# A change to a kernel

A Trainium2 kernel in raw Bass. Each change is traced through the code before it is run; then its result is given, and at the end why.

## The inputs

From the reference program:

~~~python
D_MODEL = 1024
BATCH = 1
SEQ = 256
DEPTH = 1
RNN_WIDTH = 1024
RNN_BLOCKS = 16
RNN_BLOCK_DIM = RNN_WIDTH // RNN_BLOCKS
CONV_WIDTH = 4
LRU_C = 8.0
N_HEADS = 8
HEAD_DIM = 128
ATTN_WIDTH = N_HEADS * HEAD_DIM
ROPE_DIM = HEAD_DIM // 4
ROPE_THETA = 500000.0
MOBA_BLOCK = 256
MOBA_TOPK = 3
Q_CHUNK = 256
N_EXPERTS = 32
TOP_K = 4
D_EXPERT = 1024
SWIGLU_LIMIT = 7.0
SWIGLU_ALPHA = 1.702
EXPERT_ROWS = 256
EPS = 1e-6
NEG = -1e30
kernel_name = 'hybrid_rglru_moba_moe'
_drawn_inputs = setup_inputs
def setup_inputs(seed: int = 0) -> dict:
    key = jax.random.key(seed)
    ks = jax.random.split(key, 21)
    f32 = jnp.float32
    def nrm(k, shape, scale):
        return jax.random.normal(k, shape, f32) * scale
    in_cols = 2 * RNN_WIDTH + 3 * ATTN_WIDTH + 2 * D_MODEL
    u = jax.random.uniform(ks[9], (DEPTH, RNN_WIDTH), f32, minval=0.9, maxval=0.999)
    s_lam = u ** (1.0 / LRU_C)
    return {
        'x': nrm(ks[0], (BATCH, SEQ, D_MODEL), 1.0),
        'norm_mix_g': 1.0 + nrm(ks[1], (DEPTH, D_MODEL), 0.02),
        'w_in': nrm(ks[2], (DEPTH, D_MODEL, in_cols), D_MODEL ** -0.5),
        'conv_w': nrm(ks[3], (DEPTH, CONV_WIDTH, RNN_WIDTH), CONV_WIDTH ** -0.5),
        'conv_b': nrm(ks[4], (DEPTH, RNN_WIDTH), 0.01),
        'lru_wx': nrm(ks[5], (DEPTH, RNN_BLOCKS, RNN_BLOCK_DIM, RNN_BLOCK_DIM), RNN_BLOCK_DIM ** -0.5),
        'lru_bx': nrm(ks[6], (DEPTH, RNN_WIDTH), 0.01),
        'lru_wa': nrm(ks[7], (DEPTH, RNN_BLOCKS, RNN_BLOCK_DIM, RNN_BLOCK_DIM), RNN_BLOCK_DIM ** -0.5),
        'lru_ba': nrm(ks[8], (DEPTH, RNN_WIDTH), 0.01),
        'lru_a_param': jnp.log(s_lam) - jnp.log1p(-s_lam),
        'w_proj_rnn': nrm(ks[10], (DEPTH, RNN_WIDTH, D_MODEL), RNN_WIDTH ** -0.5),
        'w_proj_attn': nrm(ks[11], (DEPTH, ATTN_WIDTH, D_MODEL), ATTN_WIDTH ** -0.5),
        'w_out': nrm(ks[12], (DEPTH, D_MODEL, D_MODEL), D_MODEL ** -0.5),
        'norm_ffn_g': 1.0 + nrm(ks[13], (DEPTH, D_MODEL), 0.02),
        'router_w': nrm(ks[14], (DEPTH, D_MODEL, N_EXPERTS), D_MODEL ** -0.5),
        'router_b': nrm(ks[15], (DEPTH, N_EXPERTS), 0.01),
        'expert_w_gu': nrm(ks[16], (DEPTH, N_EXPERTS, D_MODEL, 2 * D_EXPERT), D_MODEL ** -0.5),
        'expert_b_gu': nrm(ks[17], (DEPTH, N_EXPERTS, 2 * D_EXPERT), 0.01),
        'expert_w_down': nrm(ks[18], (DEPTH, N_EXPERTS, D_EXPERT, D_MODEL), D_EXPERT ** -0.5),
        'expert_b_down': nrm(ks[19], (DEPTH, N_EXPERTS, D_MODEL), 0.01),
        'norm_final_g': 1.0 + nrm(ks[20], (D_MODEL,), 0.02),
    }
def setup_inputs(seed=0):
    import zlib
    import numpy as np
    out = dict(_drawn_inputs(seed))
    spreads = {}
    factors = {'lru_bx': 21.683,
     'lru_ba': 34.255,
     'expert_b_gu': 8.0,
     'expert_b_down': 8.0,
     'norm_final_g': 8.727,
     'router_b': 2.706}
    for name, (base, spread) in spreads.items():
        noise = np.random.default_rng([zlib.crc32(name.encode()), seed]).standard_normal(out[name].shape)
        drawn = base * np.exp(spread * noise) if base else spread * noise
        out[name] = __import__('jax').numpy.asarray(drawn.astype(out[name].dtype))
    for name, factor in factors.items():
        out[name] = (out[name] * factor).astype(out[name].dtype)
    return out
~~~

## The kernel

This version passes the check below. Parts that the changes do not touch are left out, as marked.

~~~python
from contextlib import ExitStack
import numpy as np
import concourse.bass as bass
from concourse import mybir
D = 1024
T = 256
P = 128
KT = D // P
TT = T // P
H = 8
N_E = 32
TOP_K = 4
SLOTS = 64
PASSES = T // SLOTS
PER_PASS = N_E + 1
HALF = D // 2
EPS = 1e-6
NEG = -1e30
ROPE = 32
LRU_C = 8.0
WARM = 36
LIMIT = 7.0
ALPHA = 1.702
CONV = 4
LAND = 2
STEPS = 22
N_BLK = 20
PIECES = 4
LOW, HIGH = -3.0e38, 3.0e38
V_GMIX, V_CONVW, V_CONVB, V_BX, V_BA, V_AP, V_GFFN, V_GROW, N_VEC = 0, 1, 5, 6, 7, 8, 9, 10, 11
GU_RUN = 2
DN_RUN = 4
def program(nc, x, vecs, rope, w_in, lru_wx, lru_wa, w_proj_rnn, w_proj_attn, w_out,
            router_w, router_b, w_gu, b_gu, w_down, b_down, norm_final_g, out):
    f32, f32r, bf16, i32 = mybir.dt.float32, mybir.dt.float32r, mybir.dt.bfloat16, mybir.dt.int32
    ALU, ACT, AX = mybir.AluOpType, mybir.ActivationFunctionType, mybir.AxisListType
    ds = bass.ds
    SCALE = float(P) ** -0.5
    ctx = ExitStack()
    with ctx:
        def sb(name, shape, dt=f32):
            return ctx.enter_context(nc.sbuf_tensor(name, shape, dt))
        def sem(name):
            return ctx.enter_context(nc.semaphore(name))
        KB = 1024
        slab0 = -(-nc.sbuf_base // 32) * 32
        sb("slab", [P, 204 * KB // 4])
        def at(name, kb, shape, dt=f32):
            return nc.alloc_sbuf_tensor_at(name, shape, dt, offset=slab0 + int(kb * KB))
# ... lines 50 to 77 left out
        dn = [at(f"dn{h}", 64 + 16 * h, [P, DN_RUN, D]) for h in range(2)]
        gfin = at("gfin", 160, [P, D])
        actT = at("actT", 164, [P, 4, P])
        y_sb = at("y_sb", 166, [P, 512])
        g1, l1, act_s = (at(n, 168 + 2 * i, [P, 512]) for i, n in enumerate(("g1", "l1", "act_s")))
        wT = [at(f"wT{i}", 174 + i, [P, T]) for i in range(2)]
        xg = at("xg", 176, [P, 512])
        sel_g = [at(f"sel_g{i}", 178 + i, [P, TT, P]) for i in range(2)]
        sel = [at(f"sel{i}", 180 + i / 4, [P, TT, SLOTS], bf16) for i in range(2)]
        bsel = [at(f"bsel{i}", 180.5 + i / 8, [96, SLOTS], bf16) for i in range(2)]
        actT_last, y_last = at("actT_last", 176, [P, 4, P]), at("y_last", 170, [P, 512])
        y_hold = at("y_hold", 168, [P, 4, HALF])
        squares = at("squares", 184, [P, TT, D], bf16)
        fin = at("fin", 188, [P, TT, D])
        part = [at(f"part{i}", 184 + 4 * i, [P, TT, D], bf16) for i in range(3)]
        bias3 = at("bias3", 196, [96, 2 * D], bf16)
        bdn4, gT4 = at("bdn4", 200, [P, HALF]), at("gT4", 202, [P, T])
        sel0 = at("sel0", 203.25, [P, TT, SLOTS])
        lg, rep = at("lg", 181, [P, TT, 36]), at("rep", 181.5, [P, TT, 36])
        mask, ex = at("mask", 182, [P, TT, N_E]), at("ex", 182.25, [P, TT, N_E])
# ... lines 98 to 110 left out
        stat = sb("stat", [P, 72])
        ss, rstd = stat[:, 0:2], stat[:, 2:4]
        ss2, rstd2 = stat[:, 4:6], stat[:, 6:8]
        ss3, rstd3 = stat[:, 8:10], stat[:, 10:12]
        negm, gsum, rsum = stat[:, 12:14], stat[:, 14:16], stat[:, 16:18]
        mx = stat[:, 18:22].rearrange("p (b t) -> p b t", b=2)
        sm = stat[:, 22:26].rearrange("p (b t) -> p b t", b=2)
        cmax = stat[0:1, 26:27]
        spare = stat[:, 27:28]
        cneg, cpos = stat[:, 32:40], stat[:, 40:48]
        spu = stat[:, 48:56]
        sp2 = stat[:, 56:64]
        ss2p = stat[:, 64:72].rearrange("p (t n) -> p t n", t=TT)
        cnt_i = sb("cnt_i", [1, 1], i32)
        ps = ctx.enter_context(nc.psum_tensor("ps", [P, 8, 512], f32))
        hn_rows = hn[:, :, :].rearrange("q t (k p) -> q t k p", k=KT)
        x_rows = x_sb[:, :, :].rearrange("q t (p k) -> q t k p", k=KT)
        def by_rows(t):
            return t.rearrange("q (j p) -> q j p", j=DN_RUN)
        def by_columns(t):
            return t.rearrange("q (p j) -> q j p", j=DN_RUN)
# ... lines 132 to 137 left out
        dn_landed = [sem(f"dn_landed{h}") for h in range(2)]
# ... lines 139 to 167 left out
        lg_filled, negm_ready, ex_ready, mask_ready, pos_filled, pos_ready = (sem(n) for n in (
            "lg_filled", "negm_ready", "ex_ready", "mask_ready", "pos_filled", "pos_ready"))
        gates_ready, count_ready, gT_filled, gT_ready, y_opened = (sem(n) for n in (
            "gates_ready", "count_ready", "gT_filled", "gT_ready", "y_opened"))
        sel_ready, gathered, xg_ready = sem("sel_ready"), sem("gathered"), sem("xg_ready")
        gu_used, dn_used, gu_read = sem("gu_used"), sem("dn_used"), sem("gu_read")
        wT_filled, wT_ready, glu_ready, sig_ready, t_ready, act_ready = (sem(n) for n in (
            "wT_filled", "wT_ready", "glu_ready", "sig_ready", "t_ready", "act_ready"))
        actT_filled, actT_ready, y_ready = sem("actT_filled"), sem("actT_ready"), sem("y_ready")
        dn_early, added, held = sem("dn_early"), sem("added"), sem("held")
        moe_done, ss3_ready, var3_ready, sd3_ready, fin_ready = (sem(n) for n in (
            "moe_done", "ss3_ready", "var3_ready", "sd3_ready", "fin_ready"))
        w_gu_rows = w_gu.rearrange("l e k n -> (l e k) n")
        w_dn_rows = w_down.rearrange("l e k n -> (l e k) n")
        def most_rows(eng):
            eng.wait_ge(count_ready, 1)
            return eng.value_load(cnt_i[0:1, 0:1], min_val=0, max_val=T)
        def overflow_passes(eng, most, body):
            with eng.If(most > SLOTS):
                with eng.Fori(1, PASSES, 1) as p:
                    body(p)
        block = ctx.enter_context(nc.Block())
        @block.sync
        def _(sp):
# ... lines 192 to 197 left out
            def load_gu(row, par, wait, ms=range(4)):
                src = w_gu_rows[ds(row, D), :].rearrange("(p k) n -> p k n", p=P)
                for m in ms:
                    wait(m)
                    sp.dma_start(gu[par][m][:, :, :], src[:, GU_RUN * m:GU_RUN * m + GU_RUN, :]).then_inc(
                        gu_landed[par][m], 16)
            def load_dn(row, wait, hs=range(2)):
                for h in hs:
                    wait(h)
                    src = w_dn_rows[ds(row + h * HALF, HALF), :].rearrange("(p j) n -> p j n", p=P)
                    sp.dma_start(dn[h][:, :, :], src).then_inc(dn_landed[h], 16)
            for u, src in enumerate(blocks):
                if u >= LAND:
                    sp.wait_ge(lo_ready, PIECES * (u - LAND + 1))
                src = src.rearrange("(k p) n -> p k n", p=P)
                if u == 0:
                    sp.dma_start(land[0][:, :, 0:256], src[:, :, 0:256]).then_inc(first_landed, 16)
                    sp.dma_start(land[0][:, :, 256:512], src[:, :, 256:512]).then_inc(w_landed[0], 16)
                else:
                    sp.dma_start(land[u % LAND][:, :, :], src).then_inc(w_landed[u % LAND], 16)
                if u == 1:
                    for q in range(3):
                        sp.dma_start(b96[32 * q:32 * q + 32, :], b_gu[0]).then_inc(b96_landed, 16)
                    sp.wait_ge(bd_zeroed, 1)
                    for w, bd, landed in ((lru_wx, wx_bd, wx_landed), (lru_wa, wa_bd, wa_landed)):
                        for odd in range(2):
                            src = w[0].rearrange("(j o) i k -> o i j k", o=2)[odd]
                            sp.dma_start(bd[64 * odd:64 * odd + 64, :, 64 * odd:64 * odd + 64], src).then_inc(
                                landed, 16)
                    sp.dma_start(cos_t[:, :], rope[0]).then_inc(rope_landed, 16)
# ... lines 228 to 230 left out
                for i, (z, after) in enumerate(((z_q, 7), (z_k, 9))):
                    if u == after:
                        sp.wait_ge(evicted, 4 + (12, 16)[i])
                        for half in range(2):
                            sp.dma_start(rot[i][16 * half:16 * half + 16, :, :],
                                         z[16 * (1 - half):16 * (1 - half) + 16, :, :]).then_inc(rot_landed[i], 16)
                if u == 17:
                    sp.wait_ge(filled, 29)
# ... lines 239 to 241 left out
                if u == 13:
                    load_dn(0, lambda h: sp.wait_ge(hg_ready, 1), [1])
                if u == 15:
                    load_gu(D, 1, lambda m: sp.wait_ge(s_filled, H), [0])
                if u == 16:
                    load_gu(D, 1, lambda m: sp.wait_ge(filled, 28), [1])
            load_dn(0, lambda h: sp.wait_ge(filled, 36), [0])
            load_gu(D, 1, lambda m: sp.wait_ge(filled, 36), [2])
            load_gu(D, 1, lambda m: sp.wait_ge(mix_ready, 4), [3])
            load_gu(0, 0, lambda m: sp.wait_ge(lo_ready, 76 + 4 * m), [0, 1])
            load_gu(0, 0, lambda m: sp.wait_ge(filled, 40), [2, 3])
            with sp.Fori(1, N_E // 2, 1) as i:
                load_gu(i * (2 * D), 0, lambda m: sp.wait_ge(gu_used, 4 * (2 * i) + (m + 1 - 8)))
                load_dn(i * (2 * D) - D, lambda h: sp.wait_ge(dn_used, 4 * i + (h + 1 - 4)))
                load_gu(i * (2 * D) + D, 1, lambda m: sp.wait_ge(gu_used, 4 * (2 * i) + (m + 1 - 4)))
                load_dn(i * (2 * D), lambda h: sp.wait_ge(dn_used, 4 * i + (h + 1 - 2)))
            most = most_rows(sp)
            load_dn((N_E - 1) * D, lambda h: sp.wait_ge(dn_used, 2 * (N_E - 1) - 1), [0])
            sp.wait_ge(dn_used, 2 * (N_E - 1))
            src = w_dn_rows[(N_E - 1) * D + HALF:N_E * D, :].rearrange("(p j) n -> p j n", p=P)
            sp.dma_start(dn[1][:, 0:2, :], src[:, 0:2, :]).then_inc(dn_early, 16)
            sp.dma_start(dn[1][:, 2:4, :], src[:, 2:4, :]).then_inc(dn_landed[1], 16)
            def again(p):
                with sp.Fori(0, N_E // 2, 1) as i:
                    E, row = p * N_E + 2 * i, i * (2 * D)
                    load_gu(row, 0, lambda m: sp.wait_ge(gu_used, 4 * E + (m + 1 - 8)))
                    load_dn(row, lambda h: sp.wait_ge(dn_used, 2 * E + (h + 1 - 2)))
                    load_gu(row + D, 1, lambda m: sp.wait_ge(gu_used, 4 * E + (m + 1 - 4)))
                    load_dn(row + D, lambda h: sp.wait_ge(dn_used, 2 * E + (h + 1)))
            overflow_passes(sp, most, again)
            sp.wait_ge(fin_ready, 1)
            sp.dma_start(out[0, 0:P, :], fin[:, 0, :]).then_inc(out_landed, 16)
            sp.wait_ge(fin_ready, 3)
            sp.dma_start(out[0, P:2 * P, HALF:D], fin[:, 1, HALF:D]).then_inc(out_landed, 16)
            sp.wait_ge(out_landed, 16 * 3)
        @block.gpsimd
        def _(pool):
            steps = [0]
            def link(ins):
                steps[0] += 1
                ins.then_inc(pool_step, 1)
                pool.wait_ge(pool_step, steps[0])
# ... lines 284 to 314 left out
        def _(pe):
            mm = nc.tensor.matmul
            def keep_clock(bank, n):
                for _ in range(n):
                    mm(ps[:, bank, :], ones[:, :], ones[:, :].unsqueeze(1).to_broadcast([P, 4, P]),
                       start=True, stop=True)
# ... lines 321 to 323 left out
            for t in range(TT):
                pe.wait_ge(xs_ready, t + 1)
                for k in range(KT):
                    last = nc.tensor.transpose(ps[:, 4 + k // 2, (k % 2) * T + t * P:(k % 2) * T + (t + 1) * P],
                                               xs[:, t, k * P:(k + 1) * P], ident[:, :])
                    if t == TT - 1 and k % 2 == 1:
                        last.then_inc(xT_filled, 1)
            def transposed(h, bank, src_hi, src_lo, base=0, first=False):
                for c in range(2):
                    b = (2 * h + c) % PIECES
# ... lines 334 to 370 left out
            def z_halves(first):
                with pe.Fori(0, 2, 1) as it:
                    for h in range(first, first + 4):
                        pe.wait_ge(evicted, 4 * it + (h + 1))
                        transposed(h, h % 4, x_hi, x_lo, base=8 * it, first=h == 0)
# ... lines 376 to 386 left out
            def scores(i):
                if i == 0:
                    pe.wait_ge(rope_done, 2)
                    pe.wait_ge(gates_read, KT)
                if i >= 2:
                    pe.wait_ge(negmax_ready, i - 1)
                q, k = z_q[:, i, :], z_k[:, i, :]
                mm(ps[:, 4 + i % 2, 0:P], q[:, 0:P], k[:, 0:P], start=True, stop=True)
                mm(ps[:, 4 + i % 2, P:384], q[:, P:T], k, start=True, stop=True).then_inc(s_filled, 1)
            def transpose_p(i):
                pe.wait_ge(p_ready, i + 1)
                if i >= 1:
                    pe.wait_ge(pT_ready, i)
                for c in range(3):
                    last = nc.tensor.transpose(ps[:, 6, c * P:(c + 1) * P], s_sb[i % 2][:, c * P:(c + 1) * P],
                                               ident[:, :])
                last.then_inc(pT_filled, 1)
            def times_v(i):
                pe.wait_ge(pT_ready, i + 1)
                if i == 0:
                    pe.wait_ge(evicted, 4 + 20)
                if i >= 1:
                    pe.wait_ge(o_ready, i)
                v0, v1 = (v_sb[:, t, i * P:(i + 1) * P] for t in range(TT))
                o = ps[:, 7, 0:T]
                mm(o[:, 0:P], v0, pT[i % 2][:, 0:P], start=True, stop=True)
                mm(o[:, P:T], v0, pT[i % 2][:, P:T], start=True, stop=False)
                mm(o[:, P:T], v1, pT[i % 2][:, T:384], start=False, stop=True).then_inc(o_filled, 1)
# ... lines 415 to 438 left out
            def transpose_x1(n):
                pe.wait_ge(x1_ready, n + 1)
                for c in range(2):
                    for t in range(TT):
                        last = nc.tensor.transpose(ps[:, 4 + n, c * T + t * P:c * T + (t + 1) * P],
                                                   x_sb[:, t, (2 * n + c) * P:(2 * n + c + 1) * P], ident[:, :])
                last.then_inc(x1T_filled, 1)
            def logits(n):
                if n < 3:
                    pe.wait_ge(x1T_ready, max(n + 1, TT))
                else:
                    pe.wait_ge(x1T_last, 1)
                for t in range(TT):
                    for k in (2 * n, 2 * n + 1):
                        last = mm(ps[:, 4 + t, 0:N_E], x1T[:, k, t * P:(t + 1) * P], rw[:, k, :],
                                  start=n == 0 and k == 0, stop=n == 3 and k == KT - 1)
                if n == 3:
                    last.then_inc(lg_filled, 1)
# ... lines 457 to 467 left out
            def open_y(t):
                for h in range(2):
                    last = mm(ps[:, 2 * t + h, :], ident[:, :], x_sb[:, t, h * HALF:(h + 1) * HALF],
                              start=True, stop=False)
                last.then_inc(y_opened, 1)
# ... lines 473 to 481 left out
            keep_clock(3, 3)
            def gather(buf, bank=6):
                for k in range(KT):
                    for n, (t, q) in enumerate((t, q) for t in range(TT) for q in range(3)):
                        last = mm(ps[:, bank, k * SLOTS:(k + 1) * SLOTS], part[q][:, t, k * P:(k + 1) * P],
                                  sel[buf][:, t, :], start=n == 0, stop=n == 3 * TT - 1)
                last.then_inc(gathered, 1)
            pe.wait_ge(sel0_ready, 1)
            pe.wait_ge(hn_ready, TT)
            for half in range(2):
                if half == 1:
                    pe.wait_ge(count_ready, 1)
                for j in range(4):
                    k = 4 * half + j
                    for t in range(TT):
                        last = mm(ps[:, 6 + half, j * SLOTS:(j + 1) * SLOTS], hn[:, t, k * P:(k + 1) * P],
                                  sel0[:, t, :], start=t == 0, stop=t == TT - 1)
                last.then_inc((gathered_half, gathered)[half], 1)
            pe.wait_ge(bias_ready, 2)
            def add_b_down():
                pe.wait_ge(gates_ready, 1)
                for t in range(TT):
                    last = nc.tensor.transpose(ps[:, 7, t * P:(t + 1) * P], gates4[:, t], ident[:, :])
                last.then_inc(gT_filled, 1)
                pe.wait_ge(gT_ready, 1)
                pe.wait_ge(bdn_landed, 64)
                for q in range(4):
                    t, rows = q // 2, slice(32 * q, 32 * q + 32)
                    mm(ps[:, q, :], gT4[rows, t * P:(t + 1) * P], bdn4[rows, :], start=False, stop=False)
            def combine(par, t, y=y_sb, stop=False):
                for h in range(2):
                    last = mm(ps[:, 2 * t + h, :], wT[par][64 * h:64 * h + 64, t * P:(t + 1) * P],
                              y[64 * h:64 * h + 64, :], start=False, stop=stop)
                return last
            def up(E, X, par, first=False):
# ... lines 517 to 525 left out
                for m in range(4):
# ... lines 527 to 529 left out
                    for r in range(GU_RUN):
                        k = GU_RUN * m + r
                        for c in range(2):
                            for h in range(2):
                                last = mm(ps[64 * h:64 * h + 64, 4 + c, :], xg[:, k * SLOTS:(k + 1) * SLOTS],
                                          gu[par][m][:, r, c * D + h * HALF:c * D + (h + 1) * HALF],
                                          start=False, stop=k == KT - 1)
                    last.then_inc(gu_used, 1)
            def turn_weights(X, par, bank=7):
                pe.wait_ge(parts_ready, TT)
                pe.wait_ge(sel_ready, X + (par + 1))
                for t in range(TT):
                    last = nc.tensor.transpose(ps[:, bank, t * P:(t + 1) * P], sel_g[par][:, t, :], ident[:, :])
                last.then_inc(wT_filled, 1)
            def turn_act(E, par):
                pe.wait_ge(act_ready, E + (par + 1))
                for j in range(4):
                    last = nc.tensor.transpose(ps[:, 7, j * P:(j + 1) * P], act_s[:, j * P:(j + 1) * P], ident[:, :])
                last.then_inc(actT_filled, 1)
            def down(half, bank=6, src=actT, js=range(DN_RUN)):
                for j in js:
                    for h in range(2):
                        last = mm(ps[64 * h:64 * h + 64, bank, :], src[:, j, half * SLOTS:(half + 1) * SLOTS],
                                  dn[half][:, j, h * HALF:(h + 1) * HALF],
                                  start=half == 0 and j == 0, stop=half == 1 and j == DN_RUN - 1)
                return last
            def expert(E, X, par, meanwhile=None, first=False, at_once=False):
                up(E, X, par, first)
                turn_weights(X, par)
# ... lines 559 to 568 left out
                    combine(1 - par, 0)
                turn_act(E, par)
                if first or at_once:
                    keep_clock(4, 3)
                else:
                    combine(1 - par, 1)
                pe.wait_ge(actT_ready, E + (par + 1))
                pe.wait_ge(xg_ready, X + (par + 2))
                for half in range(2):
                    pe.wait_ge(dn_landed[half], 16 * E + 16 * (par + 1))
                    down(half).then_inc(dn_used, 1)
                if at_once:
                    pe.wait_ge(y_ready, E + (par + 1))
                    combine(par, 0)
                    combine(par, 1)
            def step(E, par, first=False):
                pe.wait_ge(wT_ready, E + par)
                up(E, E, par)
                pe.wait_ge(actT_ready, E + par)
                pe.wait_ge(sel_ready, E + (par + 2))
                gather(1 - par, 7)
                if not first:
                    for half in range(2):
                        pe.wait_ge(dn_landed[half], 16 * (E + par))
                        down(half).then_inc(dn_used, 1)
                pe.wait_ge(gu_read, E + (par + 2))
                turn_weights(E, par, 5)
# ... lines 596 to 600 left out
            def last_step():
# ... lines 602 to 604 left out
                pe.wait_ge(actT_ready, e)
                pe.wait_ge(dn_landed[0], 16 * e)
                down(0).then_inc(dn_used, 1)
                pe.wait_ge(gu_read, e + 2)
                turn_weights(e - 1, 1, 5)
                turn_act(e - 1, 1)
                pe.wait_ge(dn_landed[1], 16 * e)
                down(1).then_inc(dn_used, 1)
                pe.wait_ge(y_ready, e)
                combine(0, 0)
                pe.wait_ge(actT_ready, e + 1)
                pe.wait_ge(dn_landed[0], 16 * (e + 1))
                down(0, 4, actT_last).then_inc(dn_used, 1)
                pe.wait_ge(dn_early, 16)
                down(1, 4, actT_last, range(0, 2))
                pe.wait_ge(dn_landed[1], 16 * (e + 1))
                down(1, 4, actT_last, range(2, 4)).then_inc(dn_used, 1)
                combine(0, 1)
                pe.wait_ge(wT_ready, e + 1)
                pe.wait_ge(y_ready, e + 1)
                for t in range(TT):
                    combine(1, t, y_last, stop=True).then_inc(moe_done, 1)
            expert(0, 0, 0, lambda: (open_y(0), open_y(1)), first=True)
            expert(0, 0, 1, add_b_down)
            most = most_rows(pe)
            with pe.Fori(1, STEPS // 2, 1) as i:
# ... lines 631 to 639 left out
            def again(p):
                pe.wait_ge(held, p)
                for b in range(4):
                    mm(ps[:, b, :], ident[:, :], y_hold[:, b, :], start=True, stop=False)
                pe.wait_ge(sel_ready, PER_PASS * p)
                gather(0)
                with pe.Fori(0, N_E // 2, 1) as i:
                    for par in range(2):
                        expert(p * N_E + 2 * i, p * PER_PASS + 2 * i - 1, par, at_once=True)
                for b in range(4):
                    last = mm(ps[:, b, :], zrow[0:1, :], ones[0:1, :].unsqueeze(1).to_broadcast([1, 4, P]),
                              start=False, stop=True)
                last.then_inc(added, 1)
            overflow_passes(pe, most, again)
        @block.scalar
        def _(act):
            A = nc.scalar.activation
            act.wait_ge(spare_ready, 1)
            A(spare, spare, ACT.Sqrt)
            for t in range(TT):
# ... lines 660 to 662 left out
                act.wait_ge(var_ready, t + 1)
                A(rstd[:, t:t + 1], rstd[:, t:t + 1], ACT.Sqrt).then_inc(sd_ready, 1)
            def split_hi(q):
                u = q // PIECES
                if q == 0:
                    act.wait_ge(first_landed, 16)
                if q == 2 or q > 2 and q % PIECES == 0:
                    act.wait_ge(w_landed[u % LAND], 16 * (u // LAND + 1))
                if q >= PIECES:
                    act.wait_ge(filled, (q - PIECES) // 2 + 1)
                A(w_hi[:, q % PIECES], land[u % LAND][:, :, (q % PIECES) * P:(q % PIECES + 1) * P],
                  ACT.Copy).then_inc(hi_ready, 1)
            v_quarter = v_sb[:, :, :].rearrange("p t (c n) -> p c t n", c=4)
            def evict(h):
                act.wait_ge(filled, h + 1)
                bank = ps[:, h % 4, :].rearrange("p (c t) -> p c t", c=2)
                if 16 <= h < 20:
                    to = v_quarter[:, h - 16]
                else:
                    z = (z_x, z_gate, z_q, z_k, None, z_gr, z_ga)[h // 4]
                    to = z[:, 2 * (h % 4):2 * (h % 4) + 2, :]
                A(to, bank, ACT.Copy).then_inc(evicted, 1)
            def turn(h):
                if h < 8:
                    evict(h)
                if h + 2 < 2 * N_BLK:
                    split_hi(2 * h + 4)
                    split_hi(2 * h + 5)
                if 8 <= h < 28:
                    evict(h)
            split_hi(0)
            act.wait_ge(vec_landed, 16)
            for k in range(KT):
                if k % 2 == 0:
                    act.wait_ge(xT_filled, k // 2 + 1)
                A(x_hi[:, k, :], ps[:, 4 + k // 2, (k % 2) * T:(k % 2 + 1) * T], ACT.Copy,
                  scale=vec[:, V_GMIX, k:k + 1]).then_inc(xT_hi, 1)
            for q in range(1, PIECES):
                split_hi(q)
# ... lines 702 to 741 left out
            def exps(i):
                act.wait_ge(negmax_ready, i + 1)
                s = s_sb[i % 2]
                A(s[:, 0:P], s[:, 0:P], ACT.Exp, bias=mx[:, i % 2, 0:1], scale=SCALE, accum_out=sm[:, i % 2, 0:1])
                A(s[:, P:384], s[:, P:384], ACT.Exp, bias=mx[:, i % 2, 1:2], scale=SCALE,
                  accum_out=sm[:, i % 2, 1:2]).then_inc(p_exp, 1)
            def keep_pT(i):
                act.wait_ge(pT_filled, i + 1)
                if i >= 2:
                    act.wait_ge(o_filled, i - 1)
                A(pT[i % 2][:, :], ps[:, 6, 0:384], ACT.Copy).then_inc(pT_ready, 1)
            def keep_o(i):
                act.wait_ge(o_filled, i + 1)
                A(o_hi[:, i, :], ps[:, 7, 0:T], ACT.Copy).then_inc(ohi_ready, 1)
# ... lines 756 to 788 left out
            act.wait_ge(var2_ready, 1)
            A(rstd2, rstd2, ACT.Sqrt).then_inc(sd2_ready, 1)
            act.wait_ge(rstd2_ready, 1)
            A(hn_rows[:, 1], x_rows[:, 1], ACT.Copy, scale=rstd2[:, 1:2]).then_inc(hn_ready, 1)
            act.wait_ge(negm_ready, 1)
            for t in range(TT):
                A(ex[:, t, :], lg[:, t, 0:N_E], ACT.Exp, bias=negm[:, t:t + 1]).then_inc(ex_ready, 1)
            act.wait_ge(hn_ready, TT)
            for t in range(TT):
# ... lines 798 to 802 left out
            def expert(E, par, meanwhile=None):
                act.wait_ge(wT_filled, E + (par + 1))
                A(wT[par][:, :], ps[:, 7, 0:T], ACT.Copy).then_inc(wT_ready, 1)
                act.wait_ge(glu_ready, E + (par + 1))
                A(act_s[:, :], g1[:, :], ACT.Sigmoid, scale=ALPHA).then_inc(sig_ready, 1)
                if meanwhile:
                    meanwhile()
                act.wait_ge(dn_used, 2 * E + 2 * (par + 1))
                A(y_sb[:, :], ps[:, 6, :], ACT.Copy).then_inc(y_ready, 1)
            def keep_gates():
                act.wait_ge(gT_filled, 1)
                A(gT4[:, :], ps[:, 7, 0:T], ACT.Copy).then_inc(gT_ready, 1)
# ... lines 815 to 820 left out
            def step(E, par, first=False):
                act.wait_ge(glu_ready, E + (par + 1))
                A(act_s[:, :], g1[:, :], ACT.Sigmoid, scale=ALPHA).then_inc(sig_ready, 1)
                if not first:
                    act.wait_ge(dn_used, 2 * E + 2 * par)
                    A(y_sb[:, :], ps[:, 6, :], ACT.Copy).then_inc(y_ready, 1)
                act.wait_ge(wT_filled, E + (par + 1))
                A(wT[par][:, :], ps[:, 5, 0:T], ACT.Copy).then_inc(wT_ready, 1)
# ... lines 829 to 834 left out
            E = N_E - 2
            act.wait_ge(glu_ready, E + 2)
            A(act_s[:, :], g1[:, :], ACT.Sigmoid, scale=ALPHA).then_inc(sig_ready, 1)
            act.wait_ge(wT_filled, E + 2)
            A(wT[1][:, :], ps[:, 5, 0:T], ACT.Copy).then_inc(wT_ready, 1)
            act.wait_ge(dn_used, 2 * (E + 1))
            A(y_sb[:, :], ps[:, 6, :], ACT.Copy).then_inc(y_ready, 1)
            act.wait_ge(dn_used, 2 * (E + 2))
            A(y_last[:, :], ps[:, 4, :], ACT.Copy).then_inc(y_ready, 1)
            def again(p):
                with act.Fori(0, N_E // 2, 1) as i:
                    for par in range(2):
                        expert(p * N_E + 2 * i, par)
                act.wait_ge(added, p)
            overflow_passes(act, most, again)
            A(spare, spare, ACT.Sqrt)
            for t in range(TT):
                act.wait_ge(moe_done, t + 1)
                A(squares[:, t, :].rearrange("p (h n) -> p h n", h=2), ps[:, 2 * t:2 * t + 2, :], ACT.Square,
                  accum_out=ss3[:, t:t + 1]).then_inc(ss3_ready, 1)
                act.wait_ge(var3_ready, t + 1)
                A(rstd3[:, t:t + 1], rstd3[:, t:t + 1], ACT.Sqrt).then_inc(sd3_ready, 1)
            act.wait_ge(fin_ready, 2)
            act.dma_start(out[0, P:2 * P, 0:HALF], fin[:, 1, 0:HALF]).then_inc(out_landed, 16)
        @block.vector
        def _(dve):
            V = nc.vector
            steps = [0]
            def link(ins):
                steps[0] += 1
                ins.then_inc(dve_step, 1)
                dve.wait_ge(dve_step, steps[0])
            def rsqrt_mean(total, r, t, summed, var):
                dve.wait_ge(summed, t + 1)
                V.tensor_scalar(r[:, t:t + 1], total[:, t:t + 1], 1.0 / D, EPS, ALU.mult, ALU.add).then_inc(var, 1)
            def reciprocal_of(r, t, sd):
                dve.wait_ge(sd, t + 1)
                link(V.reciprocal(r[:, t:t + 1], r[:, t:t + 1]))
            V.memset(spare, 1.0).then_inc(spare_ready, 1)
            for t in range(TT):
                rsqrt_mean(ss, rstd, t, ss_ready, var_ready)
                reciprocal_of(rstd, t, sd_ready)
                V.tensor_scalar(xs[:, t, :], x_sb[:, t, :], rstd[:, t:t + 1], None, ALU.mult).then_inc(xs_ready, 1)
            dve.wait_ge(vec_landed, 16)
            ap = vec[:, V_AP, :]
            V.scalar_tensor_tensor(out=spu, in0=ap, scalar=-1.0, in1=ap, op0=ALU.mult, op1=ALU.max).then_inc(
                absap_ready, 1)
            for k in range(KT):
# ... lines 883 to 930 left out
            def over_heads(table):
                return table[:, :].unsqueeze(1).to_broadcast([ROPE, H, T])
            def rotate(i, z):
                dve.wait_ge(rot_landed[i], 32)
                z = z[0:ROPE, :, :]
                V.tensor_tensor(z, z, over_heads(cos_t), ALU.mult)
                link(V.tensor_tensor(rot[i][:, :, :], rot[i][:, :, :], over_heads(sin_t), ALU.mult))
                V.tensor_tensor(z, z, rot[i][:, :, :], ALU.add).then_inc(rope_done, 1)
# ... lines 939 to 956 left out
            def mask_and_max(i):
                dve.wait_ge(s_filled, i + 1)
                if i >= 2:
                    dve.wait_ge(pT_filled, i - 1)
                b, s = ps[:, 4 + i % 2, :], s_sb[i % 2]
                V.tensor_copy(s[:, P:T], b[:, P:T])
                V.tensor_tensor(s[:, 0:P], b[:, 0:P], causal[:, :], ALU.add)
                link(V.tensor_tensor(s[:, T:384], b[:, T:384], causal[:, :], ALU.add))
                V.reduce_max(mx[:, i % 2, 0:1], s[:, 0:P], AX.X)
                link(V.reduce_max(mx[:, i % 2, 1:2], s[:, P:384], AX.X))
                V.tensor_scalar(mx[:, i % 2, :], mx[:, i % 2, :], -SCALE, None, ALU.mult).then_inc(negmax_ready, 1)
                dve.wait_ge(negmax_ready, i + 1)
            def normalise(i):
                dve.wait_ge(p_exp, i + 1)
                link(V.reciprocal(sm[:, i % 2, :], sm[:, i % 2, :]))
                s = s_sb[i % 2]
                V.tensor_scalar(s[:, 0:P], s[:, 0:P], sm[:, i % 2, 0:1], None, ALU.mult)
                V.tensor_scalar(s[:, P:384], s[:, P:384], sm[:, i % 2, 1:2], None, ALU.mult).then_inc(p_ready, 1)
            def keep_o(i):
                dve.wait_ge(ohi_ready, i + 1)
                V.tensor_tensor(o_lo[:, i, :], ps[:, 7, 0:T], o_hi[:, i, :].bitcast(f32), ALU.subtract).then_inc(
                    o_ready, 1)
# ... lines 979 to 986 left out
            def two(t, k):
                return t[:, k:k + 2, :]
            def bank(b):
                return ps[:, b, :].rearrange("p (c t) -> p c t", c=2)
# ... lines 991 to 1060 left out
            def weigh(buf, e):
                for t in range(TT):
                    ins = V.tensor_scalar(sel_g[buf][:, t, :].rearrange("p (d s) -> p d s", d=2),
                                          iota[:, :].unsqueeze(1).to_broadcast([P, 2, SLOTS]),
                                          pos[:, t, ds(e, 1)], gates[:, t, ds(e, 1)], ALU.is_equal, ALU.mult)
                ins.then_inc(sel_ready, 1)
            def build(e, buf):
                V.tensor_copy(bsel[buf][:, :], ident3[:, ds(e, 1)].to_broadcast([96, SLOTS]))
                for t in range(TT):
                    V.tensor_scalar(sel[buf][:, t, :], iota[:, :], pos[:, t, ds(e, 1)], None, ALU.is_equal)
                weigh(buf, e)
            V.memset(stat[:, 30:31], 0.0).then_inc(gu_read, 1)
            def take_tokens(bank=6):
                V.tensor_tensor(xg[:, :].rearrange("p (k s) -> p k s", k=KT),
                                ps[:, bank, :].rearrange("p (k s) -> p k s", k=KT),
                                vec[:, V_GROW, :].unsqueeze(2).to_broadcast([P, KT, SLOTS]), ALU.mult).then_inc(
                    xg_ready, 1)
            for half in range(2):
                dve.wait_ge((gathered_half, gathered)[half], 1)
                V.tensor_tensor(xg[:, half * 256:(half + 1) * 256].rearrange("p (k s) -> p k s", k=4),
                                ps[:, 6 + half, 0:256].rearrange("p (k s) -> p k s", k=4),
                                vec[:, V_GROW, 4 * half:4 * half + 4].unsqueeze(2).to_broadcast([P, 4, SLOTS]),
                                ALU.mult).then_inc((xg_half, xg_ready)[half], 1)
                if half == 0:
                    dve.wait_ge(gates_ready, 1)
# ... lines 1086 to 1093 left out
            def activation(E, par):
                dve.wait_ge(gu_used, 4 * E + 4 * (par + 1))
                V.tensor_scalar(by_rows(g1[:, :]), by_columns(ps[:, 4, :]), LIMIT, None, ALU.min).then_inc(glu_ready, 1)
                V.tensor_scalar(by_rows(l1[:, :]), by_columns(ps[:, 5, :]), LIMIT, -LIMIT, ALU.min, ALU.max).then_inc(gu_read, 1)
                dve.wait_ge(gu_read, E + (par + 2))
                V.scalar_tensor_tensor(out=l1[:, :], in0=l1[:, :], scalar=1.0, in1=g1[:, :], op0=ALU.add, op1=ALU.mult).then_inc(
                    t_ready, 1)
                dve.wait_ge(t_ready, E + (par + 1))
                dve.wait_ge(sig_ready, E + (par + 1))
                V.tensor_tensor(act_s[:, :], l1[:, :], act_s[:, :], ALU.mult).then_inc(act_ready, 1)
            def keep_actT(E, par, to=actT):
                dve.wait_ge(actT_filled, E + (par + 1))
                V.tensor_copy(to[:, :, :], ps[:, 7, :].rearrange("p (j s) -> p j s", j=4)).then_inc(actT_ready, 1)
            def expert(E, X, e, par, bank=6):
                build(e + (par + 1), 1 - par)
                activation(E, par)
                dve.wait_ge(gathered, X + (par + 2))
                take_tokens(bank)
                keep_actT(E, par)
# ... lines 1113 to 1121 left out
            E = N_E - 2
# ... lines 1123 to 1125 left out
            def again(p):
                dve.wait_ge(moe_done, TT)
                V.tensor_copy(y_hold[:, :, :], ps[:, 0:4, :]).then_inc(held, 1)
                V.tensor_scalar(pos[:, :, :], pos[:, :, :], -float(SLOTS), None, ALU.add).then_inc(pos_ready, 1)
                dve.wait_ge(pos_ready, p + 1)
                build(0, 0)
                dve.wait_ge(gathered, PER_PASS * p)
                take_tokens()
                with dve.Fori(0, N_E // 2, 1) as i:
                    for par in range(2):
                        expert(p * N_E + 2 * i, p * PER_PASS + 2 * i - 1, 2 * i, par)
                dve.wait_ge(added, p)
            overflow_passes(dve, most, again)
            dve.wait_ge(gfin_landed, 16)
            rsqrt_mean(ss3, rstd3, 0, ss3_ready, var3_ready)
            reciprocal_of(rstd3, 0, sd3_ready)
            V.scalar_tensor_tensor(out=fin[:, 0, :].rearrange("p (h n) -> p h n", h=2), in0=ps[:, 0:2, :],
                                   scalar=rstd3[:, 0:1], in1=gfin[:, :].rearrange("p (h n) -> p h n", h=2),
                                   op0=ALU.mult, op1=ALU.mult).then_inc(fin_ready, 1)
            rsqrt_mean(ss3, rstd3, 1, ss3_ready, var3_ready)
            reciprocal_of(rstd3, 1, sd3_ready)
            for h in range(2):
                V.scalar_tensor_tensor(out=fin[:, 1, h * HALF:(h + 1) * HALF], in0=ps[:, 2 + h, :],
                                       scalar=rstd3[:, 1:2], in1=gfin[:, h * HALF:(h + 1) * HALF],
                                       op0=ALU.mult, op1=ALU.mult).then_inc(fin_ready, 1)
def kernel(**inputs):
    import concourse.bacc as bacc
    from concourse.bass_utils import run_bass_kernel_spmd as run
    a = {k: np.ascontiguousarray(v) for k, v in inputs.items()}
# ... lines 1155 to 1157 left out
    half = ROPE // 2
# ... lines 1159 to 1171 left out
    for name, v in named.items():
        arrays[f"in_{name}"] = v
        args[name] = nc.dram_tensor(f"in_{name}", v.shape, mybir.dt.from_np(v.dtype), kind="ExternalInput").ap()
    out = nc.dram_tensor("out_y", (1, T, D), mybir.dt.float32, kind="ExternalOutput").ap()
# ... lines 1176 to 1178 left out
~~~

## The check

Each version is built for the chip and then run in the instruction-level simulator with its race detector on. The run must end, and the outputs must be finite and agree with the reference within bounds. A version can fail by a data race, a semaphore race, a deadlock, NaN or inf, wrong values, a read of memory that it has not written, or a refusal by the build. The simulator fills memory that was never written with NaN and refuses most reads of bytes that still belong to an earlier tile.

## Change 1, to the kernel above

~~~diff
--- before.py
+++ after.py
@@ -24,6 +24,7 @@
 CONV = 4
 LAND = 2
 STEPS = 22
+LAST_ROWS = ((0, 2), (2, 3), (3, 4))
 N_BLK = 20
 PIECES = 4
 LOW, HIGH = -3.0e38, 3.0e38
@@ -85,6 +86,7 @@
         sel_g = [at(f"sel_g{i}", 178 + i, [P, TT, P]) for i in range(2)]
         sel = [at(f"sel{i}", 180 + i / 4, [P, TT, SLOTS], bf16) for i in range(2)]
         bsel = [at(f"bsel{i}", 180.5 + i / 8, [96, SLOTS], bf16) for i in range(2)]
+        dn_last = [at(f"dn_last{h}", 16 * h, [P, DN_RUN, D]) for h in range(2)]
         actT_last, y_last = at("actT_last", 176, [P, 4, P]), at("y_last", 170, [P, 512])
         y_hold = at("y_hold", 168, [P, 4, HALF])
         squares = at("squares", 184, [P, TT, D], bf16)
@@ -117,6 +119,7 @@
         sm = stat[:, 22:26].rearrange("p (b t) -> p b t", b=2)
         cmax = stat[0:1, 26:27]
         spare = stat[:, 27:28]
+        eps = stat[:, 28:29]
         cneg, cpos = stat[:, 32:40], stat[:, 40:48]
         spu = stat[:, 48:56]
         sp2 = stat[:, 56:64]
@@ -174,9 +177,10 @@
         wT_filled, wT_ready, glu_ready, sig_ready, t_ready, act_ready = (sem(n) for n in (
             "wT_filled", "wT_ready", "glu_ready", "sig_ready", "t_ready", "act_ready"))
         actT_filled, actT_ready, y_ready = sem("actT_filled"), sem("actT_ready"), sem("y_ready")
-        dn_early, added, held = sem("dn_early"), sem("added"), sem("held")
-        moe_done, ss3_ready, var3_ready, sd3_ready, fin_ready = (sem(n) for n in (
-            "moe_done", "ss3_ready", "var3_ready", "sd3_ready", "fin_ready"))
+        added, held = sem("added"), sem("held")
+        last_landed = [sem(f"last_landed{i}") for i in range(3)]
+        moe_done, ss3_ready, sd3_ready, fin_ready = (sem(n) for n in (
+            "moe_done", "ss3_ready", "sd3_ready", "fin_ready"))
         w_gu_rows = w_gu.rearrange("l e k n -> (l e k) n")
         w_dn_rows = w_down.rearrange("l e k n -> (l e k) n")
         def most_rows(eng):
@@ -256,11 +260,14 @@
                 load_gu(i * (2 * D) + D, 1, lambda m: sp.wait_ge(gu_used, 4 * (2 * i) + (m + 1 - 4)))
                 load_dn(i * (2 * D), lambda h: sp.wait_ge(dn_used, 4 * i + (h + 1 - 2)))
             most = most_rows(sp)
-            load_dn((N_E - 1) * D, lambda h: sp.wait_ge(dn_used, 2 * (N_E - 1) - 1), [0])
-            sp.wait_ge(dn_used, 2 * (N_E - 1))
-            src = w_dn_rows[(N_E - 1) * D + HALF:N_E * D, :].rearrange("(p j) n -> p j n", p=P)
-            sp.dma_start(dn[1][:, 0:2, :], src[:, 0:2, :]).then_inc(dn_early, 16)
-            sp.dma_start(dn[1][:, 2:4, :], src[:, 2:4, :]).then_inc(dn_landed[1], 16)
+            src = [w_dn_rows[(N_E - 1) * D + h * HALF:(N_E - 1) * D + (h + 1) * HALF, :].rearrange(
+                "(p j) n -> p j n", p=P) for h in range(2)]
+            sp.wait_ge(gu_used, 4 * (N_E - 2) + 1)
+            sp.dma_start(dn_last[0][:, :, :], src[0]).then_inc(dn_landed[0], 16)
+            sp.wait_ge(gu_used, 4 * (N_E - 2) + 2)
+            for i, (a, b) in enumerate(LAST_ROWS):
+                sp.dma_start(dn_last[1][:, a:b, :], src[1][:, a:b, :]).then_inc(last_landed[i], 16)
+            sp.wait_ge(dn_used, 2 * N_E)
             def again(p):
                 with sp.Fori(0, N_E // 2, 1) as i:
                     E, row = p * N_E + 2 * i, i * (2 * D)
@@ -546,7 +553,7 @@
                 for j in range(4):
                     last = nc.tensor.transpose(ps[:, 7, j * P:(j + 1) * P], act_s[:, j * P:(j + 1) * P], ident[:, :])
                 last.then_inc(actT_filled, 1)
-            def down(half, bank=6, src=actT, js=range(DN_RUN)):
+            def down(half, bank=6, src=actT, js=range(DN_RUN), dn=dn):
                 for j in js:
                     for h in range(2):
                         last = mm(ps[64 * h:64 * h + 64, bank, :], src[:, j, half * SLOTS:(half + 1) * SLOTS],
@@ -575,7 +582,7 @@
                 pe.wait_ge(actT_ready, E + (par + 1))
                 pe.wait_ge(xg_ready, X + (par + 2))
                 for half in range(2):
-                    pe.wait_ge(dn_landed[half], 16 * E + 16 * (par + 1))
+                    pe.wait_ge(dn_landed[half], 16 * E + 16 * (par + 1) - 16 * (at_once and half))
                     down(half).then_inc(dn_used, 1)
                 if at_once:
                     pe.wait_ge(y_ready, E + (par + 1))
@@ -614,11 +621,11 @@
                 combine(0, 0)
                 pe.wait_ge(actT_ready, e + 1)
                 pe.wait_ge(dn_landed[0], 16 * (e + 1))
-                down(0, 4, actT_last).then_inc(dn_used, 1)
-                pe.wait_ge(dn_early, 16)
-                down(1, 4, actT_last, range(0, 2))
-                pe.wait_ge(dn_landed[1], 16 * (e + 1))
-                down(1, 4, actT_last, range(2, 4)).then_inc(dn_used, 1)
+                down(0, 4, actT_last, dn=dn_last).then_inc(dn_used, 1)
+                for i, (a, b) in enumerate(LAST_ROWS):
+                    pe.wait_ge(last_landed[i], 16)
+                    last = down(1, 4, actT_last, range(a, b), dn_last)
+                last.then_inc(dn_used, 1)
                 combine(0, 1)
                 pe.wait_ge(wT_ready, e + 1)
                 pe.wait_ge(y_ready, e + 1)
@@ -852,8 +859,8 @@
                 act.wait_ge(moe_done, t + 1)
                 A(squares[:, t, :].rearrange("p (h n) -> p h n", h=2), ps[:, 2 * t:2 * t + 2, :], ACT.Square,
                   accum_out=ss3[:, t:t + 1]).then_inc(ss3_ready, 1)
-                act.wait_ge(var3_ready, t + 1)
-                A(rstd3[:, t:t + 1], rstd3[:, t:t + 1], ACT.Sqrt).then_inc(sd3_ready, 1)
+                act.wait_ge(ss3_ready, t + 1)
+                A(rstd3[:, t:t + 1], ss3[:, t:t + 1], ACT.Sqrt, scale=1.0 / D, bias=eps).then_inc(sd3_ready, 1)
             act.wait_ge(fin_ready, 2)
             act.dma_start(out[0, P:2 * P, 0:HALF], fin[:, 1, 0:HALF]).then_inc(out_landed, 16)
         @block.vector
@@ -870,6 +877,7 @@
             def reciprocal_of(r, t, sd):
                 dve.wait_ge(sd, t + 1)
                 link(V.reciprocal(r[:, t:t + 1], r[:, t:t + 1]))
+            V.memset(eps, EPS)
             V.memset(spare, 1.0).then_inc(spare_ready, 1)
             for t in range(TT):
                 rsqrt_mean(ss, rstd, t, ss_ready, var_ready)
@@ -1137,12 +1145,10 @@
                 dve.wait_ge(added, p)
             overflow_passes(dve, most, again)
             dve.wait_ge(gfin_landed, 16)
-            rsqrt_mean(ss3, rstd3, 0, ss3_ready, var3_ready)
             reciprocal_of(rstd3, 0, sd3_ready)
             V.scalar_tensor_tensor(out=fin[:, 0, :].rearrange("p (h n) -> p h n", h=2), in0=ps[:, 0:2, :],
                                    scalar=rstd3[:, 0:1], in1=gfin[:, :].rearrange("p (h n) -> p h n", h=2),
                                    op0=ALU.mult, op1=ALU.mult).then_inc(fin_ready, 1)
-            rsqrt_mean(ss3, rstd3, 1, ss3_ready, var3_ready)
             reciprocal_of(rstd3, 1, sd3_ready)
             for h in range(2):
                 V.scalar_tensor_tensor(out=fin[:, 1, h * HALF:(h + 1) * HALF], in0=ps[:, 2 + h, :],
~~~

### Trace

1. The diff, in order.
- `LAST_ROWS = ((0, 2), (2, 3), (3, 4))`: new row split of the last down half.
- `dn_last[h]` at slab KB 0 and 16, 16 KiB each per partition, `[P, 4, D]` f32.
- `eps = stat[:, 28:29]`: new column.
- Semaphores: `dn_early` and `var3_ready` go, `last_landed[0..2]` come.
- SP: expert 31's down weights go to `dn_last`, behind `gu_used` 121 and 122 in place of `dn_used` 61 and 62. Half 0 increments `dn_landed[0]`, half 1 increments `last_landed[i]`. A wait `dn_used >= 64` follows.
- PE: `down` gains the parameter `dn`; `expert` lowers the half 1 wait by 16 under `at_once`; `last_step` reads `dn_last`, half 1 in three pieces.
- ACT: the final Sqrt reads `ss3` with `scale=1.0 / D, bias=eps`.
- DVE: `V.memset(eps, EPS)` is added and two `rsqrt_mean` calls on `ss3` go.

2. Row split. The ranges (0,2), (2,3), (3,4) cover j = 0..3 once. In `down`, `start=half == 0 and j == 0` opens bank 4 in `down(0, 4, actT_last, dn=dn_last)`, and `stop` falls at half 1, j = 3. One `dn_used` comes from each half, so expert 31 ends at 64 as before.

3. Do the new buffers overlay live data? A tile of 4·1024·4 bytes is 16 KiB, so `dn_last` covers KB 0..32. The `gu` placement is left out. The waits imply that `dn_last[0]` lies on `gu[0][0]` and `dn_last[1]` on `gu[0][1]`, each also 2·2048·4 = 16 KiB. `gu_used` rises by one per m, so expert 30's m = 0 gives 4·30 + 1 = 121 and m = 1 gives 122. Expert 31 is odd and reads `gu[1]`. On that placement the overlay is ordered behind the last reader. The printed lines support it but do not prove it.

4. Are the overflow passes safe on KB 0..32? SP waits `dn_used >= 64` before `again`, so `dn_last` has been read by then. Without that wait, `load_gu(row, 0, ...)` at E = 32 would need only `gu_used >= 121`. The added wait closes this.

5. Counts in `again`. `dn_landed[1]` gets one load for each of experts 0..30, 31 loads or 496. The first overflow load brings 512, and `16 * 32 + 16 - 16` is 512. Half 0 got 32 loads, so the first overflow use wants 528, which matches. Later passes keep the offset of 16.

6. `eps`. Column 28 is clear of `spare` (27), the scratch `stat[:, 30:31]` and `cneg` (32..39). DVE writes it just before the `spare` memset that carries `spare_ready`. ACT waits for `spare_ready` at its head, and reads `eps` only after many later DVE results. The Trainium skill's PSUM page says VectorE queues are strict FIFO. The chain through `glu_ready` and others also lies far behind the memset, with `link` waits between.

7. Final norm. ACT accumulates `ss3[:, t]`, increments `ss3_ready`, waits t + 1, then computes sqrt(ss3/D + eps). This is the earlier formula, and the same-engine read after write has a wait. A `[P, 1]` bias and an immediate scale are legal for an activation. DVE still waits on `sd3_ready` before the reciprocal, and that follows ACT's Square read of the same banks, so the removed `ss3_ready` wait on DVE takes no order with it. No printed waiter on `var3_ready` or `dn_early` remains.

8. Semaphore `dn_landed[0]`: which transfers can be in flight together? The expert 0 load gives 16. The SP loop for i = 1..15 loads experts 2i-1 and 2i. At i = 1, expert 1's half 0 waits `dn_used >= 1` and expert 2's waits 3, each behind the use of the previous contents. At i = 8, expert 16 waits `dn_used >= 32 - 1 = 31`, which is expert 15's first half. At i = 15, expert 29 waits 57 and expert 30 waits 59, each one load at a time. PE had waited for the previous load before producing each of those uses. After expert 30's load the semaphore reaches 31·16 = 496.

9. The next increment of `dn_landed[0]` was ordered by `dn_used >= 2·31 - 1 = 61`. PE reaches 61 only after `pe.wait_ge(dn_landed[0], 16 * e)` with e = 31, that is 496, and expert 30's `down(0)`. So expert 31's transfer could not begin before expert 30's had landed and been read. That wait is deleted.

10. Does `gu_used >= 121` give the same order? In `step`, `up` of the current expert comes before the `down` calls of the previous one. `up` of expert 30 therefore raises `gu_used` to 121..124 before expert 29's down brings `dn_used` to 59 and 60. SP issues expert 30's `dn[0]` load behind 59 and its `dn[1]` load behind 60. By then 121 is already met. `most_rows` waits for `count_ready`, which was raised before the expert loop. Nothing on SP then holds back `sp.dma_start(dn_last[0][:, :, :], src[0]).then_inc(dn_landed[0], 16)`.

11. Could another line make SP wait for expert 30's half 0 to land? Between the two issues SP has only the `dn_used >= 60` wait, `count_ready` and `gu_used >= 121`. None depends on that load: `dn_used` 60 is expert 29's second half, and its producer waits for `dn_landed[1]` at 480. The parts of `step` and `last_step` left out are on PE and cannot add a wait to SP.

12. Consequence by number. `dn_landed[0]` stands at 480 with two DMAs of 16 increments each in flight. PE's wait for 496 in `last_step` can be met by, say, 12 increments of expert 30's load and 4 of expert 31's. The Trainium skill's DMA page states that such a wait can pass before the first DMA has landed when two in flight share a semaphore, and that one issuing queue does not give FIFO completion. `down(0)` could then read `dn[0]` part stale. The later wait for 512 covers both and is sound, but the 496 wait is not.

13. Half 1. `dn_landed[1]` gets nothing after expert 30's load until `again`, and each `last_landed[i]` has one DMA and one wait for 16. The race is confined to half 0.

14. Ranking. Placement, counts, bias column and accumulation close on the printed lines, apart from the left-out `gu` offsets. The shared `dn_landed[0]` holds in the dependency structure on every schedule, because no line orders expert 31's increments after PE's wait for 496. The forecast is a semaphore race, reported at that wait; stale weights would be its result.

Verdict before the run: it fails with a semaphore race (chance of passing: 8 in 100).

### Result

The version failed with a semaphore race.

~~~text
SemaphoreRace: PE (I-3831) waits for semaphore $120 dn_landed0 >= 496, which can be met by SP (I-329) (incremented it to 496) and also by SP (I-351) (incremented it to 512): on hardware the wait may pass after either.
~~~

## Trying a fix

Steps 9 to 12 found it: `SP (I-329)` is expert 30's load to 496, `SP (I-351)` expert 31's to 512, and PE's wait for 496 separates neither. SP needs a landing wait before the second; this keeps every count and the early buffers.

~~~diff
--- before.py
+++ after.py
@@ -264,4 +264,5 @@
                 "(p j) n -> p j n", p=P) for h in range(2)]
             sp.wait_ge(gu_used, 4 * (N_E - 2) + 1)
+            sp.wait_ge(dn_landed[0], 16 * (N_E - 1))
             sp.dma_start(dn_last[0][:, :, :], src[0]).then_inc(dn_landed[0], 16)
             sp.wait_ge(gu_used, 4 * (N_E - 2) + 2)
~~~

SP now issues the increments to 512 only after those to 496 have arrived, so PE's wait for 496 cannot count them. Expert 30's transfer is already issued and its landing needs nothing later from SP, so no cycle arises. `dn_landed[1]` and `last_landed` need no such wait, and overflow counts stay. The remaining risk is a fault hidden behind this one, likely in the left-out `gu` placement under `dn_last`. Chance of passing: 87 in 100.

The patched version passed the check.

The run confirms that the ordered landings pass in the simulator; it was not run on a chip. The patch cures the fault but orders more than needed: it gives up the overlap of the two half 0 loads and, as SP issues in order, holds back the `last_landed` pieces too. "SP needs a landing wait" is too strong: a separate semaphore for expert 31's half 0, with PE's wait for 512 in `last_step` moved to it and the half 0 overflow counts lowered by 16, would also do.

## Why change 1 failed

The rule comes from the Trainium skill's DMA page: a wait for one DMA's count can pass early when a later DMA, whose increments it does not count, is in flight beside it on the same semaphore. In the starting kernel, `dn_used, 2 * (N_E - 1) - 1` protected these lines: it held the last load until PE had waited for expert 30's rows and read them.

A chip would be exposed: the DMA page reports stale data read in this pattern. `down(0)` could use expert 29's rows left in `dn[0]`; no rate was measured.

The trace in hindsight. The forecast was right. Steps 9 to 12 decided it, and the message gives the same numbers. Step 3 rested on the left-out `gu` offsets and said so. The failing result does not settle that doubt; the patched version keeps the overlay on the same `gu_used` waits and passes in the simulator. Step 5's 528 for half 0 stays right in the patched version, which leaves the counts as they were. No second fault was named.

To carry over. When a wait before a DMA is removed or replaced by an earlier one, as when a load gets its own buffer, check whether the old wait also ordered that DMA's increments on a shared semaphore. They must come after each wait that does not count them, or after the increments that this wait counts.
